# A change to a kernel

A Trainium2 kernel in Tile for eight cores. Each change is traced through the code before it is run; then its result is given, and at the end why.

## The inputs

From the reference program:

~~~python
D_MODEL = 1024
BATCH = 1
SEQ = 512
DEPTH = 1
CHUNK = 64
GMLP_BLOCK = 128
GMLP_WIDTH = D_MODEL
GMLP_GROUPS = 8
GMLP_GROUP_DIM = GMLP_WIDTH // GMLP_GROUPS
MLSTM_HEADS = 4
MLSTM_HEAD_DIM = 256
MLSTM_WIDTH = MLSTM_HEADS * MLSTM_HEAD_DIM
CONV_K = 4
FFN_DIM = 4 * D_MODEL
EPS = 1e-6
OFF_U = 0
OFF_V = OFF_U + GMLP_WIDTH
OFF_Q = OFF_V + GMLP_WIDTH
OFF_K = OFF_Q + MLSTM_WIDTH
OFF_MV = OFF_K + MLSTM_WIDTH
OFF_O = OFF_MV + MLSTM_WIDTH
OFF_I = OFF_O + MLSTM_WIDTH
OFF_F = OFF_I + MLSTM_HEADS
OFF_GA = OFF_F + MLSTM_HEADS
OFF_GB = OFF_GA + D_MODEL
IN_COLS = OFF_GB + D_MODEL
kernel_name = "hybrid_gmlp_mlstm_adaln_block"
_first_inputs = setup_float32
_narrow_inputs = setup_float32
~~~

The reference program's inputs, by name, type and shape, before any split over the cores:

~~~text
x: bfloat16 [1, 512, 1024]
c: bfloat16 [1, 1024]
w_ada: bfloat16 [1, 1024, 6144]
b_ada: bfloat16 [1, 6144]
norm1_g: bfloat16 [1, 1024]
w_in: bfloat16 [1, 1024, 8200]
conv_w: bfloat16 [1, 4, 2048]
conv_b: bfloat16 [1, 2048]
mlstm_gate_b: bfloat16 [1, 2, 4]
gmlp_ln_g: bfloat16 [1, 1024]
gmlp_ln_b: bfloat16 [1, 1024]
gmlp_ws: bfloat16 [1, 8, 128, 128]
gmlp_bs: bfloat16 [1, 8, 128]
mlstm_hn_g: bfloat16 [1, 1024]
w_out: bfloat16 [1, 1024, 1024]
norm2_g: bfloat16 [1, 1024]
w_ff1: bfloat16 [1, 1024, 4096]
w_ff2: bfloat16 [1, 4096, 1024]
final_g: bfloat16 [1024]
~~~

## The kernel

This version passes the check below. Lines that stand in the diff are not repeated here, as marked.

~~~python
import math
import numpy as np
import concourse.bass as bass
from concourse import mybir
from concourse.libnrt import (
    TRN2_NUM_CORES_PER_NODE,
    PhysicalAddress,
    get_dma_mask_from_physical,
    logical_to_physical_core_id,
)
AF = mybir.ActivationFunctionType
OP = mybir.AluOpType
AX = mybir.AxisListType
BF = mybir.dt.bfloat16
F32 = mybir.dt.float32
G8 = [list(range(8))]
EPS = 1e-6
NODE = TRN2_NUM_CORES_PER_NODE
def input_shard_spec():
    ax = ("core_a", "core_b", "hbm")
    return {
        "gmlp_ln_g": (None, ax),
        "gmlp_ln_b": (None, ax),
        "mlstm_hn_g": (None, ax),
        "norm2_g": (None, ax),
        "final_g": (ax,),
        "gmlp_ws": (None, ax, None, None),
        "gmlp_bs": (None, ax, None),
        "w_out": (None, None, ax),
        "w_ff1": (None, None, ax),
        "w_ff2": (None, ax, None),
    }
def kernel(tc, ins, outs):
    nc = tc.nc
    ET = mybir.EngineType
    with (
        tc.sbuf_pool(name="sb", bufs=1) as sb,
        tc.psum_pool(name="ps", bufs=6) as psp,
        tc.psum_pool(name="psl", bufs=1) as psl,
        tc.manual_schedule(engines={ET.PE, ET.Activation, ET.DVE, ET.Pool, ET.SP}),
    ):
        emit(tc, nc, sb, psp, psl, ins, outs[0])
def emit(tc, nc, sb, psp, psl, ins, out):
    V_, S_, P_, G_ = nc.vector, nc.scalar, nc.tensor, nc.gpsimd
    def tile(shape, dt, name):
        return sb.tile(shape, dt, name=name)
    def psf():
        return psp.tile([128, 512], F32, name="pf", tag="ps")
    def psb():
        return psp.tile([128, 1024], BF, name="pb", tag="ps")
    def gather(*pairs):
        with tc.collective(replica_groups=G8, shared_outs=[d for d, _ in pairs], sems=1) as cc:
            inc = 0
            for d, s in pairs:
                inc += cc.remote_dma_broadcast_einops(d, s, remote_sem=cc.sems[0], repeat="R p f -> S p R f")
            cc.wait_inc(cc.sems[0], inc, acquire=[d for d, _ in pairs])
    def all_to_all(dst, src):
        with tc.collective(replica_groups=G8, shared_outs=[dst], sems=1) as cc:
            inc = cc.remote_dma_broadcast_einops(dst, src, remote_sem=cc.sems[0], rearrange="R p S f -> S p R f")
            cc.wait_inc(cc.sems[0], inc, acquire=[dst])
    def pair_exchange(other, mine):
        with tc.collective(replica_groups=G8, shared_outs=[other], sems=2) as cc:
            passed = cc.remote_sem_update_broadcast(cc.sems[1]).ins
            for arm in tc.SwitchCoreId([mybir.EngineType.Pool], n=4 * NODE):
                r = arm.logical % 8
                dst = arm.logical - r + (r ^ 1)
                phys = logical_to_physical_core_id(dst % NODE, arm.node_id_4, trn_type="TRN2")
                pa = PhysicalAddress.from_phys(phys)
                mask = get_dma_mask_from_physical(arm.pa.phys, phys)
                cc.remote_dma(other, mine, remote_sem=cc.sems[0], pid=pa.pnc, routing_id=pa.rid, dma_engine_mask=mask)
                n = bin(mask).count("1")
            cc.wait_inc(cc.sems[0], n, acquire=[other])
            cc.wait_inc(cc.sems[1], passed.remote_sem_inc(), acquire=[other])
    def after(inst, prev):
        tc.add_manual_dep(inst.ins, prev.ins.name, mybir.DependencyInfo(mybir.DependencyClass.Sync, mybir.DependencyReason.DATA), reason="pace loads")
    tab = np.zeros((8, 20), np.float32)
    for r in range(8):
        tab[r, r] = 1.0
        tab[r, 8 + r // 2] = 1.0
        tab[r, 12 + (r // 2) * 2] = 0.5
        tab[r, 12 + (r // 2) * 2 + 1] = 0.5
# ... lines 82 to 135 stand in the diff
    V_.memset(zeros[:], 0.0)
    onesf = tile([128, 128], F32, "onesf")
    V_.memset(onesf[:], 1.0)
    onesb = tile([128, 1], BF, "onesb")
    V_.memset(onesb[:], 1.0)
    ln64 = tile([128, 1], F32, "ln64")
    V_.memset(ln64[:], math.log(64.0))
    halo = [tile([128, 515], BF, f"halo{i}") for i in range(2)]
    for i in range(2):
        V_.memset(halo[i][:, 0:3], 0.0)
# ... lines 146 to 151 stand in the diff
    def misc(n):
        a = used[0]
        used[0] += n
        return pw[:, a:a + n]
    def warm(n, w=256):
        for _ in range(n):
            P_.matmul(pw[:, 0:w], zerob[:, 0:128], zerob[:, 0:w], start=True, stop=True)
    pp = psb()
    P_.transpose(pp[:, 0:8], crow[:, :], ident[0:8, 0:8])
    cf = tile([128, 8], F32, "cf")
    ct = tile([128, 8], F32, "ct")
    cact = tile([128, 8], BF, "cact")
    S_.activation(ct[:], pp[:, 0:8], AF.Tanh, scale=0.5)
    V_.tensor_scalar(cf[:], pp[:, 0:8], 0.5, None, op0=OP.mult)
    V_.scalar_tensor_tensor(cact[:], in0=ct[:], scalar=1.0, in1=cf[:], op0=OP.add, op1=OP.mult)
    ssq = tile([128, 4], F32, "ssq")
    rst = tile([128, 4], F32, "rst")
# ... lines 169 to 175 stand in the diff
    m1s = tile([128, 2], F32, "m1s")
    mod1 = tile([128, 8, 2], F32, "mod1")
    mod1f = mod1[:].rearrange("p r i -> p (r i)")
    A1 = tile([128, 8], F32, "A1")
    def x_sq(b):
        if b == 1:
            V_.scalar_tensor_tensor(junk2[:], in0=xt[b][:], scalar=1.0, in1=xt[b][:], op0=OP.mult, op1=OP.mult, accum_out=ssq[:, b:b + 1])
        else:
            S_.activation(junk[:], xt[b][:], AF.Square, accum_out=ssq[:, b:b + 1])
        G_.tensor_scalar(rst[:, b:b + 1], ssq[:, b:b + 1], 1.0 / 1024, EPS, op0=OP.mult, op1=OP.add)
        G_.tensor_tensor(rst[:, b:b + 1], rst[:, b:b + 1], nhalf[:, 0:1], op=OP.pow)
    def x_sc(b):
# ... lines 188 to 260 stand in the diff
    with nc.allow_low_precision("one-hot selection, exact in bf16"):
        V_.tensor_reduce(wg2[:], wgt[:], axis=AX.X, op=OP.add)
    gbt = tile([128, 2, 4], F32, "gbt")
# ... lines 264 to 286 stand in the diff
        S_.copy(halo[0][:, t0:t0 + 256], p_[:, 0:256])
        V_.tensor_copy(halo[1][:, t0:t0 + 256], p_[:, 256:512])
    mine = [tile([128, 2, 256], BF, f"mine{c}") for c in range(2)]
    other = [tile([128, 2, 256], BF, f"other{c}") for c in range(2)]
    def conv(c):
        p_ = psf()
        t0 = c * 256
        for i in range(2):
            for j in range(4):
                P_.matmul(p_[:, i * 256:(i + 1) * 256], dg[:, i * 4 + j, :], halo[i][:, t0 + j:t0 + j + 256], start=(j == 0), stop=(j == 3))
        return p_
    def silu(c, p_):
        for i in range(2):
# ... lines 300 to 328 stand in the diff
            pnat[c] = psf()
        t0 = (2 * c + b) * 128
        for k in range(8):
            P_.matmul(pnat[c][:, b * 256:(b + 1) * 256], xn[k][:, t0:t0 + 128], wn[:, k, :], start=(k == 0), stop=(k == 7))
    nat(0, 0)
    pab = psf()
# ... lines 335 to 340 stand in the diff
    E = [tile([128, 512 - 128 * b], BF, f"E{b}") for b in range(4)]
    def dmask(c):
        V_.tensor_tensor(dM[:, 2 * c:2 * c + 2, :], Mb[:, c * 256:(c + 1) * 256].rearrange("p (b t) -> p b t", t=128), maskb[:].unsqueeze(1).to_broadcast([128, 2, 128]), op=OP.add)
    def expo(b, t0, t1, masked=False):
# ... lines 345 to 359 stand in the diff
        P_.matmul(pMc[:, b:b + 1], Mb[:, b * 128:(b + 1) * 128], identf[:, 0:1], start=True, stop=True)
    Mc = tile([128, 4], F32, "Mc")
# ... lines 362 to 372 stand in the diff
        todo = []
        for b in range(2 * c + 2):
            t0 = max(b * 128, c * 256)
            todo.append((b, t0, t1 - t0))
        banks = []
        off = 512
        for b, t0, n in todo:
            if off + n > 512:
                banks.append(psf())
                off = 0
            s = banks[-1][:, off:off + n]
            off += n
            tt = t0 - c * 256
            P_.matmul(s, mine[b // 2][:, 1, (b % 2) * 128:(b % 2 + 1) * 128], mine[c][:, 0, tt:tt + n], start=True, stop=False)
            P_.matmul(s, other[b // 2][:, 1, (b % 2) * 128:(b % 2 + 1) * 128], other[c][:, 0, tt:tt + n], start=False, stop=True)
            e0 = t0 - b * 128
            V_.tensor_tensor(P[b][:, e0:e0 + n], s, E[b][:, e0:e0 + n], op=OP.mult)
    pden = misc(4)
    gvn = tile([128, 4, 128], BF, "gvn")
    st = [tile([128, 4, 2], F32, f"st{c}") for c in range(2)]
    sta = [tile([128, 8, 8], F32, f"sta{c}") for c in range(2)]
    bn = tile([128, 8, 6], F32, "bn")
    sq = tile([128, 2, 4], F32, "sqm")
    Dt = tile([128, 4], F32, "Dt")
    def nums(c):
        for b in range(2):
            tb = 2 * c + b
            for s in range(tb + 1):
                P_.matmul(pnum[:, tb * 128:(tb + 1) * 128], P[s][:, (tb - s) * 128:(tb - s + 1) * 128], V[:, s, :], start=(s == 0), stop=(s == tb))
            for s in range(tb + 1):
                P_.matmul(pden[:, tb:tb + 1], P[s][:, (tb - s) * 128:(tb - s + 1) * 128], onesb[:], start=(s == 0), stop=(s == tb))
    def gelu_nat(c):
        S_.activation(gvn[:, 2 * c:2 * c + 2, :], pnat[c][:].rearrange("p (b n) -> p b n", n=256)[:, :, 0:128], AF.Gelu_apprx_tanh)
    def bnstat(c, src, kind):
        for b in range(2):
            j = c * 4 + kind * 2 + b
            V_.bn_stats(bn[:, j, :], src(2 * c + b))
        for b in range(2):
            j = c * 4 + kind * 2 + b
# ... lines 412 to 424 stand in the diff
        tm = tile([128, 8, 8], F32, f"tm{c}")
        V_.tensor_tensor(tm[:], sta[c][:].rearrange("p r f -> p f r"), selw[:], op=OP.mult)
        V_.tensor_reduce(red[c][:].rearrange("p b f -> p (b f)"), tm[:], axis=AX.X, op=OP.add)
        V_.tensor_tensor(rs[c][:], red[c][:, :, 0], red[c][:, :, 0], op=OP.mult)
        V_.tensor_tensor(rs[c][:], red[c][:, :, 1], rs[c][:], op=OP.subtract)
        V_.tensor_tensor(rs[c][:], rs[c][:], epsD[c][:], op=OP.add)
        G_.tensor_tensor(rs[c][:], rs[c][:], nhalf[:], op=OP.pow)
    acts = {}
    def gate(nm, c):
        t0 = c * 256
        p_ = psf()
        for k in range(8):
            P_.matmul(p_[:, 0:256], wcol[nm][:, k, :], xn[k][:, t0:t0 + 256], start=(k == 0), stop=(k == 7))
        a = tile([128, 256], BF, f"{nm}_a{c}")
        if nm == "u":
            S_.activation(a[:], p_[:, 0:256], AF.Gelu_apprx_tanh)
# ... lines 441 to 454 stand in the diff
    P_.transpose(pp3[:, 128:256], wsn[:], ident[:])
    v2 = tile([128, 4], F32, "v2")
    V_.tensor_copy(v2[:], pp3[:, 0:4])
    wsT = tile([128, 128], BF, "wsT")
    V_.tensor_copy(wsT[:], pp3[:, 128:256])
    V_.memset(wsT[64:128, 0:64], 0.0)
    browf = tile([1, 128], F32, "browf")
    V_.tensor_copy(browf[:], brow[:])
# ... lines 463 to 473 stand in the diff
        u1 = tile([128, 256], BF, f"U1{c}")
        V_.tensor_scalar(u1[:], acts["ga", c][:], 0.5, 0.5, op0=OP.mult, op1=OP.add)
        V_.tensor_tensor(u1[:], u1[:], acts["u", c][:], op=OP.mult)
        gt = tile([128, 256], BF, f"Gt{c}")
        g2 = tile([128, 256], BF, f"G2{c}")
        V_.tensor_scalar(gt[:], acts["gb", c][:], 0.5, 0.5, op0=OP.mult, op1=OP.add)
        V_.tensor_scalar(g2[:], acts["o", c][:], 0.5, 0.5, op0=OP.mult, op1=OP.add)
        V_.scalar_tensor_tensor(gt[:], in0=gt[:], scalar=v2[:, 1:2], in1=g2[:], op0=OP.mult, op1=OP.mult)
        U1[c], Gt[c] = u1, gt
    vn = tile([128, 4, 128], BF, "vn")
    hn = tile([128, 4, 128], BF, "hn")
    T2 = tile([128, 128], F32, "T2")
    mgall = [tile([128, 8, 256], BF, f"ma{c}") for c in range(2)]
    def norms(c):
        for b in range(2):
            tb = 2 * c + b
            V_.tensor_scalar(hn[:, tb, :], pnum[:, tb * 128:(tb + 1) * 128], red[c][:, 2 + b, 0:1], rs[c][:, 2 + b:3 + b], op0=OP.subtract, op1=OP.mult)
        for b in range(2):
            tb = 2 * c + b
            V_.tensor_scalar(vn[:, tb, :], gvn[:, tb, :], red[c][:, b, 0:1], rs[c][:, b:b + 1], op0=OP.subtract, op1=OP.mult)
    def mixtr(c):
        phT = psb()
        pmix = psf()
        for b in range(2):
            P_.transpose(phT[:, b * 128:(b + 1) * 128], hn[:, 2 * c + b, :], ident[:])
        for b in range(2):
            P_.matmul(pmix[:, b * 128:(b + 1) * 128], vn[:, 2 * c + b, :], wsT[:], start=True, stop=True)
        return phT, pmix
    def merge(c, phT, pmix):
        m = tile([128, 256], BF, f"m{c}")
        Y = tile([128, 256], BF, f"Y{c}")
# ... lines 505 to 547 stand in the diff
    A2 = tile([128, 1], F32, "A2")
    sh2 = tile([128, 8], BF, "sh2")
    V_.tensor_tensor(tmo[:], mf, sel[:, 0:8].unsqueeze(1).to_broadcast([128, 4, 8]), op=OP.mult)
# ... lines 551 to 558 stand in the diff
    hsall = [tile([128, 8, 2], F32, f"hsall{c}") for c in range(2)]
    def stage_out(c):
        t0 = c * 256
        po = psf()
        for k in range(8):
            P_.matmul(po[:, 0:256], wout[:, k, :], mgall[c][:, k, :], start=(k == 0), stop=(k == 7))
# ... lines 565 to 571 stand in the diff
        for b in range(2):
            P_.matmul(pst[:, b:b + 1], hq[:, b * 128:(b + 1) * 128], onesb[:], start=True, stop=True)
# ... lines 574 to 579 stand in the diff
            P_.matmul(pt[:, b * 128:(b + 1) * 128], hT[:, (2 * c + b) * 128:(2 * c + b + 1) * 128], identf[:], start=True, stop=True)
        S_.copy(hTt[:, 2 * c:2 * c + 2, :], pt[:, 0:256].rearrange("p (b t) -> p b t", t=128))
    def rstd_cols(src, nb, name):
        r = tile([128, nb], F32, name)
        V_.tensor_reduce(r[:], src, axis=AX.X, op=OP.add)
        V_.tensor_scalar(r[:], r[:], 1.0 / 1024, EPS, op0=OP.mult, op1=OP.add)
        G_.tensor_tensor(r[:], r[:], nhalf[:, 0:nb], op=OP.pow)
        return r
    fts = [None, None]
    def stage_ff1(c):
        pff = []
        for f in range(4):
            if f % 2 == 0:
                bank = psf()
            p_ = bank[:, (f % 2) * 256:(f % 2 + 1) * 256]
            for k in range(8):
                P_.matmul(p_, wff1[:, k, f * 128:(f + 1) * 128], hall[c][:, k, :], start=(k == 0), stop=(k == 7))
            pff.append(p_)
            if f == 0:
                r = rstd_cols(hsall[c][:].rearrange("p r b -> p b r"), 2, f"hr{c}")
            if f == 1:
                prb = psf()
                for b in range(2):
                    P_.matmul(prb[:, b * 128:(b + 1) * 128], r[:, b:b + 1].to_broadcast([128, 128]), identf[:], start=True, stop=True)
                rB = tile([128, 256], F32, f"rB{c}")
                S_.copy(rB[:], prb[:, 0:256])
        ft = []
        for f in range(4):
            t1 = tile([128, 256], F32, f"t1{c}{f}")
            t2 = tile([128, 256], BF, f"ft{c}{f}")
            V_.tensor_tensor(t1[:], pff[f], rB[:], op=OP.mult)
            V_.tensor_scalar(t1[:], t1[:], b1[:, f:f + 1], 0.0, op0=OP.add, op1=OP.max)
            S_.activation(t2[:], t1[:], AF.Square)
            ft.append(t2)
        fts[c] = ft
    def ff2_block(b, dst):
        c, tb = b // 2, (b % 2) * 128
        for nh in range(2):
            p_ = psf()
            for f in range(4):
                P_.matmul(p_[:], fts[c][f][:, tb:tb + 128], wff2[:, f, nh * 512:(nh + 1) * 512], start=(f == 0), stop=(f == 3))
            o = dst[:, nh * 4:(nh + 1) * 4, :]
            if nh == 0:
                S_.copy(o, p_[:].rearrange("p (s n) -> p s n", n=128))
            else:
                V_.tensor_copy(o, p_[:].rearrange("p (s n) -> p s n", n=128))
    oall = {}
    osall = {}
    def stage_red(bs, fa):
        nb = len(bs)
        p_ = psf()
        for k in range(8):
            P_.matmul(p_[:, 0:nb * 128], ident[:], fa[:, k, :], start=(k == 0), stop=(k == 7))
        y = tile([128, nb * 128], BF, f"y{bs[0]}")
        h2 = tile([128, nb, 128], F32, f"h2{bs[0]}")
        s = tile([128, nb], F32, f"os{bs[0]}")
        hj = tile([128, 128], F32, f"hj{bs[0]}")
        V_.tensor_tensor(h2[:], p_[:, 0:nb * 128].rearrange("p (b n) -> p b n", n=128), g2B.unsqueeze(1).to_broadcast([128, nb, 128]), op=OP.mult)
        V_.tensor_tensor(h2[:], h2[:], hTt[:, bs[0]:bs[0] + nb, :], op=OP.add)
        for i in range(nb):
            S_.activation(hj[:], h2[:, i, :], AF.Square, accum_out=s[:, i:i + 1])
        V_.tensor_tensor(y[:].rearrange("p (b n) -> p b n", n=128), h2[:], fgB.unsqueeze(1).to_broadcast([128, nb, 128]), op=OP.mult)
        oa = tile([128, 8, nb * 128], BF, f"oa{bs[0]}")
        osa = tile([128, 8, nb], F32, f"osa{bs[0]}")
        gather((oa[:], y[:]), (osa[:], s[:]))
        return oa, osa
    def stage_fin(bs, oa, osa):
        nb = len(bs)
        r = rstd_cols(osa[:].rearrange("p r b -> p b r"), nb, f"or{bs[0]}")
        for i in range(nb):
# ... lines 650 to 664 stand in the diff
    gf = tile([128, 2, 128], F32, "gf")
# ... lines 666 to 671 stand in the diff
    fs01 = tile([128, 8, 2, 128], BF, "fs01")
    ff2_block(0, fs01[:, :, 0, :])
    ff2_block(1, fs01[:, :, 1, :])
    fa01 = tile([128, 8, 256], BF, "fa01")
    all_to_all(fa01[:], fs01[:].rearrange("p s b n -> p s (b n)"))
    stage_ff1(1)
    o01 = stage_red([0, 1], fa01)
    fs, fa = {}, {}
    for b in (2, 3):
        fs[b] = tile([128, 8, 128], BF, f"fs{b}")
        fa[b] = tile([128, 8, 128], BF, f"fa{b}")
        ff2_block(b, fs[b][:])
        all_to_all(fa[b][:], fs[b][:])
    stage_fin([0, 1], *o01)
    o2 = stage_red([2], fa[2])
    o3 = stage_red([3], fa[3])
    stage_fin([2], *o2)
    stage_fin([3], *o3)
~~~

## The check

Each version is built for the chip and then run in the instruction-level simulator with its race detector on. The run must end, and the outputs must be finite and agree with the reference within bounds. A version can fail by a data race, a semaphore race, a deadlock, NaN or inf, wrong values, a read of memory that it has not written, or a refusal by the build. The simulator fills memory that was never written with NaN and refuses most reads of bytes that still belong to an earlier tile. Tile gives a tile its slot at its first write; tiles of one tag take their slots in the order in which the code first writes them, while other ready work may be reordered; a deadlock over slots is found when the kernel is built. The race detector takes semaphore waits and drains, with what follows from them, as order. Queue order serves between TensorE's matmuls and transposes, except in the row-tile case below; on another engine it does not order a compute instruction's write after an earlier compute instruction's read, whatever the distance. It also counts as data races, when nothing orders them, two engines on one PSUM bank and 32-partition quadrant, reads included; two matmuls from different row tiles of one tiling mode into one bank and quadrant; and two Pool instructions in which different Q7 cores both read or both write the same 16 partitions, the cores being counted from each operand's start partition. A wait on an engine's compute instruction covers its earlier compute instructions. Most reads of SBUF or PSUM bytes last written under another tensor's name are refused, padding included.

## Change 1, to the kernel above

~~~diff
--- before.py
+++ after.py
@@ -82,54 +82,61 @@
     dtab = nc.inline_tensor(tab, name="seltab")
     crow = tile([8, 128], BF, "crow")
     pk1 = tile([14, 128], BF, "pk1")
+    pk3 = tile([4, 128], BF, "pk3")
+    gb8 = tile([128, 8], BF, "gb8")
+    wsn = tile([128, 128], BF, "wsn")
+    brow = tile([1, 128], BF, "brow")
+    bsrow = tile([1, 128], BF, "bsrow")
     xt = [tile([128, 1024], BF, f"xt{b}") for b in range(4)]
-    dma, adma = nc.sync.dma_start, nc.scalar.dma_start
+    dma, adma, gdma = nc.sync.dma_start, nc.scalar.dma_start, nc.gpsimd.dma_start
     def xload(eng, b):
         eng(out=xt[b][:], in_=ins["x"][0, b * 128:(b + 1) * 128, :])
     xload(dma, 0)
+    xload(adma, 1)
+    gdma(out=crow[:], in_=ins["c"][0].rearrange("(k p) -> k p", p=128))
     xload(dma, 2)
-    adma(out=crow[:], in_=ins["c"][0].rearrange("(k p) -> k p", p=128))
-    xload(adma, 1)
     xload(adma, 3)
-    adma(out=pk1[6:14, :], in_=ins["norm1_g"][0].rearrange("(k p) -> k p", p=128))
     pid = nc.sync.partition_id()
     wada_v = ins["w_ada"][0].rearrange("(k p) n -> p k n", p=128)
     win_v = ins["w_in"][0].rearrange("(k p) n -> p k n", p=128)
     wada1 = tile([128, 8, 256], BF, "wada1")
     dma(out=wada1[:], in_=wada_v[:, :, bass.ds(pid * 256, 256)])
     dma(out=pk1[0:2, :], in_=ins["b_ada"][0, bass.ds(pid * 256, 256)].rearrange("(k p) -> k p", p=128))
-    dma(out=pk1[2:6, :], in_=ins["b_ada"][0, bass.ds(pid * 512 + 2048, 512)].rearrange("(k p) -> k p", p=128))
     sel = tile([128, 20], F32, "sel")
-    dma(out=sel[:], in_=dtab[bass.ds(pid, 1), :].to_broadcast([128, 20]))
     pkc = tile([10, 128], BF, "pkc")
-    dma(out=pkc[0:8, :], in_=ins["conv_w"][0].rearrange("j (a n) -> j a n", a=2)[:, :, bass.ds(pid * 128, 128)])
-    dma(out=pkc[8:10, :], in_=ins["conv_b"][0].rearrange("(a n) -> a n", a=2)[:, bass.ds(pid * 128, 128)])
     wg8 = tile([128, 8, 8], BF, "wg8")
-    dma(out=wg8[:], in_=win_v[:, :, 6144:6152])
-    gb8 = tile([128, 8], BF, "gb8")
-    dma(out=gb8[:], in_=ins["mlstm_gate_b"][:, :, :].rearrange("a b c -> a (b c)").to_broadcast([128, 8]))
     wcol = {}
     def colw(nm, off):
         w = tile([128, 8, 128], BF, f"w_{nm}")
         wcol[nm] = w
         return w[:], win_v[:, :, bass.ds(pid * 128 + off, 128)]
+    dma(out=pkc[0:8, :], in_=ins["conv_w"][0].rearrange("j (a n) -> j a n", a=2)[:, :, bass.ds(pid * 128, 128)])
+    dma(out=pkc[8:10, :], in_=ins["conv_b"][0].rearrange("(a n) -> a n", a=2)[:, bass.ds(pid * 128, 128)])
     o_, i_ = colw("q", 2048)
     dma(out=o_, in_=i_)
+    dma(out=sel[:], in_=dtab[bass.ds(pid, 1), :].to_broadcast([128, 20]))
+    dma(out=wg8[:], in_=win_v[:, :, 6144:6152])
+    wko, wki = colw("k", 3072)
+    dma(out=wko[:, 0:4, :], in_=wki[:, 0:4, :])
     identf = tile([128, 128], F32, "identf")
     G_.memset(identf[:], 1.0)
     G_.affine_select(out=identf[:], in_=identf[:], compare_op=OP.is_equal, fill=0.0, base=0, pattern=[[-1, 128]], channel_multiplier=1)
+    gdma(out=pk1[6:14, :], in_=ins["norm1_g"][0].rearrange("(k p) -> k p", p=128))
+    gdma(out=gb8[:], in_=ins["mlstm_gate_b"][:, :, :].rearrange("a b c -> a (b c)").to_broadcast([128, 8]))
     triu = tile([128, 128], F32, "triu")
     G_.memset(triu[:], 1.0)
     G_.affine_select(out=triu[:], in_=triu[:], compare_op=OP.is_ge, fill=0.0, base=0, pattern=[[1, 128]], channel_multiplier=-1)
     maskb = tile([128, 128], F32, "maskb")
     G_.memset(maskb[:], 0.0)
     G_.affine_select(out=maskb[:], in_=maskb[:], compare_op=OP.is_ge, fill=1e30, base=0, pattern=[[1, 128]], channel_multiplier=-1)
+    nhalf = tile([128, 4], F32, "nhalf")
+    V_.memset(nhalf[:], -0.5)
     zerob = tile([128, 512], BF, "zerob")
     V_.memset(zerob[:], 0.0)
-    nhalf = tile([128, 4], F32, "nhalf")
-    V_.memset(nhalf[:], -0.5)
     dummy = tile([128, 4], F32, "dummy")
-    S_.activation(dummy[:], nhalf[:], AF.Tanh)
+    def preload(func):
+        S_.activation(dummy[:], nhalf[:], func)
+    preload(AF.Tanh)
     ident = tile([128, 128], BF, "ident")
     V_.tensor_copy(ident[:], identf[:])
     zeros = tile([128, 512], F32, "zeros")
@@ -146,6 +153,10 @@
     epsD = [tile([128, 4], F32, f"epsD{c}") for c in range(2)]
     for c in range(2):
         V_.memset(epsD[c][:], EPS)
+    spx = tile([128, 4], F32, "spx")
+    V_.memset(spx[:, 0:1], 0.0)
+    selw = tile([128, 8, 8], F32, "selw")
+    V_.memset(selw[:, 0:4, :], 0.125)
     pw = psl.tile([128, 512], F32, name="pw")
     pnum = psl.tile([128, 512], F32, name="pnum")
     used = [256]
@@ -169,7 +180,8 @@
     junk = tile([128, 1024], BF, "junk")
     junk2 = tile([128, 1024], BF, "junk2")
     xs = [tile([128, 1024], BF, f"xs{b}") for b in range(4)]
-    pxT = [psb() for _ in range(4)]
+    pxT = [psb() for _ in range(5)]
+    xT = [pxT[j][:, o * 512:(o + 1) * 512] for j, o in ((0, 0), (0, 1), (1, 0), (1, 1), (2, 0), (2, 1), (3, 0), (4, 0))]
     v1 = tile([128, 14], F32, "v1")
     vC = tile([128, 10], F32, "vC")
     cbh = tile([128, 2], F32, "cbh")
@@ -188,73 +200,50 @@
         V_.tensor_scalar(xs[b][:], xt[b][:], rst[:, b:b + 1], None, op0=OP.mult)
     def x_tr(b):
         for k in range(8):
-            P_.transpose(pxT[k // 2][:, (k % 2) * 512 + b * 128:(k % 2) * 512 + (b + 1) * 128], xs[b][:, k * 128:(k + 1) * 128], ident[:])
+            P_.transpose(xT[k][:, b * 128:(b + 1) * 128], xs[b][:, k * 128:(k + 1) * 128], ident[:])
     for b in range(4):
         x_sq(b)
+    gdma(out=pk3[0:1, :], in_=ins["gmlp_ln_g"][:, :])
+    gdma(out=pk3[1:2, :], in_=ins["mlstm_hn_g"][:, :])
+    gdma(out=pk3[2:3, :], in_=ins["norm2_g"][:, :])
+    gdma(out=pk3[3:4, :], in_=ins["final_g"][:].unsqueeze(0))
+    pm = misc(2)
+    warm(12)
     x_sc(0)
     x_sc(1)
-    x_sc(2)
-    x_sc(3)
-    warm(14)
     x_tr(0)
     warm(2)
     x_tr(1)
     warm(2)
-    x_tr(2)
     P_.transpose(pp[:, 16:30], pk1[:, :], ident[0:14, 0:14])
     P_.transpose(pp[:, 32:42], pkc[:, :], ident[0:10, 0:10])
     V_.tensor_copy(v1[:], pp[:, 16:30])
-    V_.tensor_copy(vC[:], pp[:, 32:42])
-    pm = misc(2)
+    x_sc(2)
     for i in range(2):
         for k in range(8):
             P_.matmul(pm[:, i:i + 1], wada1[:, k, i * 128:(i + 1) * 128], cact[:, k:k + 1], start=(k == 0), stop=(k == 7))
     i_m1s = V_.tensor_tensor(m1s[:], pm, v1[:, 0:2], op=OP.add)
     gather((mod1[:], m1s[:]))
+    x_sc(3)
+    x_tr(2)
+    warm(2)
     x_tr(3)
-    warm(4)
+    warm(8)
+    V_.tensor_copy(vC[:], pp[:, 32:42])
     V_.tensor_scalar(cbh[:], vC[:, 8:10], 0.5, None, op0=OP.mult)
     dg = tile([128, 8, 128], BF, "dg")
     for a in range(2):
         for j in range(4):
             G_.tensor_scalar(dg[:, a * 4 + j, :], ident[:], vC[:, j * 2 + a:j * 2 + a + 1], None, op0=OP.mult)
-    loads = [i_m1s]
-    def load(o, i, lag=None):
-        d = dma(out=o, in_=i)
-        if lag is not None:
-            after(d, loads[-lag])
-        loads.append(d)
-        return d
-    load(*colw("k", 3072), 1)
+    after(dma(out=wko[:, 4:8, :], in_=wki[:, 4:8, :]), i_m1s)
     wn = tile([128, 8, 256], BF, "wn")
-    load(wn[:, :, 128:256], win_v[:, :, bass.ds(pid * 128 + 4096, 128)])
-    load(wn[:, :, 0:128], win_v[:, :, bass.ds(pid * 128 + 1024, 128)], 2)
-    pk3 = tile([4, 128], BF, "pk3")
-    dma(out=pk3[0:1, :], in_=ins["gmlp_ln_g"][:, :])
-    dma(out=pk3[1:2, :], in_=ins["mlstm_hn_g"][:, :])
-    dma(out=pk3[2:3, :], in_=ins["norm2_g"][:, :])
-    dma(out=pk3[3:4, :], in_=ins["final_g"][:].unsqueeze(0))
-    wsn = tile([128, 128], BF, "wsn")
-    brow = tile([1, 128], BF, "brow")
-    bsrow = tile([1, 128], BF, "bsrow")
-    dma(out=wsn[:], in_=ins["gmlp_ws"][0, 0])
-    dma(out=brow[:], in_=ins["gmlp_ln_b"][:, :])
-    dma(out=bsrow[:], in_=ins["gmlp_bs"][0])
-    for nm, off in (("u", 0), ("ga", 6152), ("gb", 7176), ("o", 5120)):
-        load(*colw(nm, off), 2)
-    xo = tile([128, 4, 128], BF, "xo")
-    load(xo[:], ins["x"][0].rearrange("(b p) d -> p b d", p=128)[:, :, bass.ds(pid * 128, 128)], 2)
-    wada2 = tile([128, 8, 512], BF, "wada2")
-    for q in range(4):
-        load(wada2[:, 2 * q:2 * q + 2, :], wada_v[:, 2 * q:2 * q + 2, bass.ds(pid * 512 + 2048, 512)], 2)
-    wout = tile([128, 8, 128], BF, "wout")
-    load(wout[:], ins["w_out"][0].rearrange("(k p) n -> p k n", p=128), 2)
-    wff1 = tile([128, 8, 512], BF, "wff1")
-    for q in range(4):
-        load(wff1[:, 2 * q:2 * q + 2, :], ins["w_ff1"][0].rearrange("(k p) n -> p k n", p=128)[:, 2 * q:2 * q + 2, :], 2)
-    wff2 = tile([128, 4, 1024], BF, "wff2")
-    for q in range(4):
-        load(wff2[:, q, :], ins["w_ff2"][0, q * 128:(q + 1) * 128, :], 2)
+    dma(out=wn[:, :, 128:256], in_=win_v[:, :, bass.ds(pid * 128 + 4096, 128)])
+    dma(out=wn[:, :, 0:128], in_=win_v[:, :, bass.ds(pid * 128 + 1024, 128)])
+    gdma(out=wsn[:], in_=ins["gmlp_ws"][0, 0])
+    gdma(out=brow[:], in_=ins["gmlp_ln_b"][:, :])
+    gdma(out=bsrow[:], in_=ins["gmlp_bs"][0])
+    o_, i_ = colw("u", 0)
+    dma(out=o_, in_=i_)
     wgt = tile([128, 16, 4], F32, "wgt")
     wg2 = tile([128, 16], BF, "wg2")
     V_.tensor_tensor(wgt[:], wg8[:].rearrange("p k (g h) -> p (k g) h", h=4), sel[:, 8:12].unsqueeze(1).to_broadcast([128, 16, 4]), op=OP.mult)
@@ -264,23 +253,24 @@
     gb2 = tile([128, 2], F32, "gb2")
     V_.tensor_tensor(gbt[:], gb8[:].rearrange("p (g h) -> p g h", h=4), sel[:, 8:12].unsqueeze(1).to_broadcast([128, 2, 4]), op=OP.mult)
     V_.tensor_reduce(gb2[:], gbt[:], axis=AX.X, op=OP.add)
-    selw = tile([128, 8, 8], F32, "selw")
-    V_.memset(selw[:, 0:4, :], 0.125)
     V_.tensor_copy(selw[:, 4:8, :], sel[:, 12:20].unsqueeze(1).to_broadcast([128, 4, 8]))
     V_.scalar_tensor_tensor(A1[:], in0=mod1f[:, 8:16], scalar=1.0, in1=v1[:, 6:14], op0=OP.add, op1=OP.mult)
     xn = [tile([128, 512], BF, f"xn{k}") for k in range(8)]
-    for k in range(8):
-        src = pxT[k // 2][:, (k % 2) * 512:(k % 2 + 1) * 512]
-        if k % 3 != 1:
-            V_.tensor_scalar(xn[k][:], src, A1[:, k:k + 1], mod1f[:, k:k + 1], op0=OP.mult, op1=OP.add)
+    order = [0, 2, 1, 4, 3, 5, 7, 6]
+    for k in order:
+        if k in (2, 3, 7):
+            S_.activation(xn[k][:], xT[k], AF.Identity, bias=mod1f[:, k:k + 1], scale=A1[:, k:k + 1])
         else:
-            S_.activation(xn[k][:], src, AF.Identity, bias=mod1f[:, k:k + 1], scale=A1[:, k:k + 1])
-    def qkproj(c):
+            V_.tensor_scalar(xn[k][:], xT[k], A1[:, k:k + 1], mod1f[:, k:k + 1], op0=OP.mult, op1=OP.add)
+    preload(AF.Softplus)
+    def qkproj(c, fill=0):
         p_ = psf()
         t0 = c * 256
-        for i, nm in enumerate("qk"):
-            for k in range(8):
-                P_.matmul(p_[:, i * 256:(i + 1) * 256], wcol[nm][:, k, :], xn[k][:, t0:t0 + 256], start=(k == 0), stop=(k == 7))
+        for j, k in enumerate(order):
+            for i, nm in enumerate("qk"):
+                P_.matmul(p_[:, i * 256:(i + 1) * 256], wcol[nm][:, k, :], xn[k][:, t0:t0 + 256], start=(j == 0), stop=(j == 7))
+            if j < 7:
+                warm(fill)
         return p_
     def halos(c, p_):
         t0 = 3 + c * 256
@@ -300,29 +290,42 @@
             th = tile([128, 256], F32, f"th{c}{i}")
             S_.activation(th[:], p_[:, i * 256:(i + 1) * 256], AF.Tanh, scale=0.5, bias=cbh[:, i:i + 1])
             V_.tensor_scalar(th[:], th[:], 1.0, None, op0=OP.add)
-            V_.scalar_tensor_tensor(mine[c][:, i, :], in0=p_[:, i * 256:(i + 1) * 256], scalar=vC[:, 8 + i:9 + i], in1=th[:], op0=OP.add, op1=OP.mult)
+            last = V_.scalar_tensor_tensor(mine[c][:, i, :], in0=p_[:, i * 256:(i + 1) * 256], scalar=vC[:, 8 + i:9 + i], in1=th[:], op0=OP.add, op1=OP.mult)
         pair_exchange(other[c][:], mine[c][:])
-    pq0 = qkproj(0)
-    halos(0, pq0)
+        return last
+    pq0 = qkproj(0, 1)
     pg = misc(8)
     for b in range(4):
         for k in range(8):
             P_.matmul(pg[:, b * 2:b * 2 + 2], xn[k][:, b * 128:(b + 1) * 128], wg2[:, 2 * k:2 * k + 2], start=(k == 0), stop=(k == 7))
+    halos(0, pq0)
     gv = tile([128, 4, 2], F32, "gv")
     V_.tensor_tensor(gv[:], pg.rearrange("p (b g) -> p b g", g=2), gb2[:].unsqueeze(1).to_broadcast([128, 4, 2]), op=OP.add)
     sp = tile([128, 4], F32, "sp")
     S_.activation(sp[:], gv[:, :, 1], AF.Softplus, scale=-1.0)
+    preload(AF.Exp)
     pc0 = conv(0)
     pF = misc(4)
-    for j in range(4):
-        P_.matmul(pF[:, j:j + 1], triu[:], sp[:, j:j + 1], start=True, stop=(j == 0))
-        for jp in range(j):
-            P_.matmul(pF[:, j:j + 1], onesf[:], sp[:, jp:jp + 1], start=False, stop=(jp == j - 1))
+    P_.matmul(pF, triu[:], sp[:], start=True, stop=False)
+    V_.tensor_tensor_scan(spx[:, 1:4], sp[:, 0:3], zeros[:, 0:3], 0.0, OP.add, OP.add)
+    P_.matmul(pF, onesf[:], spx[:], start=False, stop=True)
     Fn = tile([128, 4], F32, "Fn")
     ac = tile([128, 4], F32, "ac")
     V_.tensor_copy(Fn[:], pF)
     V_.tensor_tensor(ac[:], gv[:, :, 0], Fn[:], op=OP.add)
-    silu(0, pc0)
+    i_ex0 = silu(0, pc0)
+    def load_after(inst, *pairs):
+        for i, (o, src) in enumerate(pairs):
+            d = dma(out=o, in_=src)
+            if i == 0:
+                after(d, inst)
+    wada2 = tile([128, 8, 512], BF, "wada2")
+    a2 = [(wada2[:, 4 * q:4 * q + 4, :], wada_v[:, 4 * q:4 * q + 4, bass.ds(pid * 512 + 2048, 512)]) for q in range(2)]
+    wout = tile([128, 8, 128], BF, "wout")
+    wff1 = tile([128, 8, 512], BF, "wff1")
+    wff2 = tile([128, 4, 1024], BF, "wff2")
+    xo = tile([128, 4, 128], BF, "xo")
+    load_after(i_ex0, colw("ga", 6152), colw("gb", 7176), colw("o", 5120), a2[0])
     pnat = [None, None]
     def nat(c, b):
         if b == 0:
@@ -335,6 +338,7 @@
     for b in range(4):
         P_.matmul(pab[:, b * 128:(b + 1) * 128], ac[:, b:b + 1].to_broadcast([128, 128]), identf[:], start=True, stop=True)
     nat(0, 1)
+    pq1 = qkproj(1)
     Mb = tile([128, 512], F32, "Mb")
     V_.tensor_tensor_scan(Mb[:], pab[:], zeros[:], 0.0, OP.max, OP.max)
     dM = tile([128, 4, 128], F32, "dM")
@@ -345,15 +349,13 @@
         src = dM[:, b, :] if masked else Mb[:, t0:t1]
         S_.activation(E[b][:, t0 - b * 128:t1 - b * 128], src, AF.Exp, scale=-1.0, bias=ac[:, b:b + 1])
     dmask(0)
-    dmask(1)
-    expo(0, 128, 512)
+    expo(0, 128, 256)
     expo(0, 0, 128, True)
     expo(1, 128, 256, True)
-    pq1 = qkproj(1)
-    halos(1, pq1)
     V = tile([128, 4, 128], BF, "V")
     def vcopy(c):
         V_.tensor_copy(V[:, 2 * c:2 * c + 2, :], pnat[c][:].rearrange("p (b n) -> p b n", n=256)[:, :, 128:256])
+    dmask(1)
     vcopy(0)
     pMc = misc(4)
     for b in range(4):
@@ -362,11 +364,13 @@
     V_.tensor_tensor(Mc[:], pMc, Fn[:], op=OP.subtract)
     sm = tile([128, 4], F32, "sm")
     S_.activation(sm[:], Mc[:], AF.Exp, scale=-1.0, bias=ln64[:, 0:1])
+    expo(0, 256, 512)
     expo(1, 256, 512)
     expo(2, 384, 512)
     expo(2, 256, 384, True)
     expo(3, 384, 512, True)
-    pc1 = conv(1)
+    halos(1, pq1)
+    preload(AF.Gelu_apprx_tanh)
     P = [tile([128, 512 - 128 * b], BF, f"P{b}") for b in range(4)]
     def scores(c):
         t1 = (c + 1) * 256
@@ -412,13 +416,14 @@
             V_.bn_aggr(st[c][:, kind * 2 + b, :], bn[:, j, :])
     def stat_send(c):
         V_.tensor_tensor(sq[:, c, :], st[c][:, :, 0], st[c][:, :, 0], op=OP.mult)
-        V_.tensor_tensor(st[c][:, :, 1], st[c][:, :, 1], sq[:, c, :], op=OP.add)
+        done = V_.tensor_tensor(st[c][:, :, 1], st[c][:, :, 1], sq[:, c, :], op=OP.add)
         gather((sta[c][:], st[c][:].rearrange("p b f -> p (b f)")))
         d = pden[:, 2 * c:2 * c + 2]
         D = Dt[:, 2 * c:2 * c + 2]
         V_.scalar_tensor_tensor(D, in0=d, scalar=-1.0, in1=sm[:, 2 * c:2 * c + 2], op0=OP.mult, op1=OP.max)
         V_.tensor_tensor(D, d, D, op=OP.max)
         V_.scalar_tensor_tensor(epsD[c][:, 2:4], in0=D, scalar=EPS, in1=D, op0=OP.mult, op1=OP.mult)
+        return done
     red = [tile([128, 4, 2], F32, f"red{c}") for c in range(2)]
     rs = [tile([128, 4], F32, f"rs{c}") for c in range(2)]
     def stat_use(c):
@@ -441,14 +446,20 @@
         else:
             S_.activation(a[:], p_[:, 0:256], AF.Tanh, scale=0.5)
         acts[nm, c] = a
+    head_src = lambda tb: pnum[:, tb * 128:(tb + 1) * 128]
+    gelu_src = lambda tb: gvn[:, tb, :]
     scores(0)
+    gelu_nat(0)
+    pc1 = conv(1)
+    nums(0)
+    bnstat(0, gelu_src, 0)
     silu(1, pc1)
-    gelu_nat(0)
     gate("u", 0)
-    nums(0)
-    bnstat(0, lambda tb: pnum[:, tb * 128:(tb + 1) * 128], 1)
-    bnstat(0, lambda tb: gvn[:, tb, :], 0)
-    stat_send(0)
+    bnstat(0, head_src, 1)
+    i_st0 = stat_send(0)
+    load_after(i_st0, a2[1], (wout[:], ins["w_out"][0].rearrange("(k p) n -> p k n", p=128)),
+               (xo[:], ins["x"][0].rearrange("(b p) d -> p b d", p=128)[:, :, bass.ds(pid * 128, 128)]),
+               (pk1[2:6, :], ins["b_ada"][0, bass.ds(pid * 512 + 2048, 512)].rearrange("(k p) -> k p", p=128)))
     gate("ga", 0)
     pp3 = psb()
     P_.transpose(pp3[:, 0:4], pk3[:, :], ident[0:4, 0:4])
@@ -463,11 +474,13 @@
     bsrowf = tile([1, 128], F32, "bsrowf")
     V_.tensor_copy(bsrowf[:], bsrow[:])
     gate("gb", 0)
-    gate("o", 0)
     pr = psf()
     P_.matmul(pr[0:1, 0:128], onesb[:], wsT[:], start=True, stop=True)
     rrow = tile([1, 128], F32, "rrow")
     V_.tensor_copy(rrow[:], pr[0:1, 0:128])
+    gate("o", 0)
+    P_.matmul(pr[:, 128:256], browf[:], rrow[:], start=True, stop=False)
+    P_.matmul(pr[:, 128:256], onesf[0:1, :], bsrowf[:], start=False, stop=True)
     U1 = [None, None]
     Gt = [None, None]
     def premerge(c):
@@ -505,43 +518,44 @@
         V_.tensor_tensor(m[:], phT[:, 0:256], Gt[c][:], op=OP.mult)
         V_.scalar_tensor_tensor(Y[:].rearrange("p (b t) -> p b t", t=128), in0=pmix[:, 0:256].rearrange("p (b t) -> p b t", t=128), scalar=v2[:, 0:1], in1=T2[:].unsqueeze(1).to_broadcast([128, 2, 128]), op0=OP.mult, op1=OP.add)
         V_.tensor_tensor(Y[:], Y[:], U1[c][:], op=OP.mult)
-        V_.tensor_tensor(m[:], m[:], Y[:], op=OP.add)
+        done = V_.tensor_tensor(m[:], m[:], Y[:], op=OP.add)
         gather((mgall[c][:], m[:]))
+        return done
+    stat_use(0)
+    V_.tensor_copy(T2[:], pr[:, 128:256])
     premerge(0)
-    stat_use(0)
     nat(1, 0)
-    P_.matmul(pr[:, 128:256], browf[:], rrow[:], start=True, stop=False)
-    P_.matmul(pr[:, 128:256], onesf[0:1, :], bsrowf[:], start=False, stop=True)
-    V_.tensor_copy(T2[:], pr[:, 128:256])
+    nat(1, 1)
     norms(0)
-    nat(1, 1)
+    h0 = mixtr(0)
     gelu_nat(1)
-    vcopy(1)
+    S_.copy(V[:, 2:4, :], pnat[1][:].rearrange("p (b n) -> p b n", n=256)[:, :, 128:256])
+    i_m0 = merge(0, *h0)
+    load_after(i_m0, *[(wff1[:, 4 * q:4 * q + 4, :], ins["w_ff1"][0].rearrange("(k p) n -> p k n", p=128)[:, 4 * q:4 * q + 4, :]) for q in range(2)])
     scores(1)
-    h0 = mixtr(0)
-    merge(0, *h0)
-    gate("u", 1)
-    nums(1)
-    bnstat(1, lambda tb: gvn[:, tb, :], 0)
-    bnstat(1, lambda tb: pnum[:, tb * 128:(tb + 1) * 128], 1)
-    stat_send(1)
-    gate("ga", 1)
     pm2 = misc(4)
+    pb2 = psb()
+    P_.transpose(pb2[:, 0:14], pk1[:, :], ident[0:14, 0:14])
     for i in range(4):
         for k in range(8):
             P_.matmul(pm2[:, i:i + 1], wada2[:, k, i * 128:(i + 1) * 128], cact[:, k:k + 1], start=(k == 0), stop=(k == 7))
+    v12 = tile([128, 4], F32, "v12")
+    V_.tensor_copy(v12[:], pb2[:, 2:6])
     m2s = tile([128, 4], F32, "m2s")
-    V_.tensor_tensor(m2s[:], pm2, v1[:, 2:6], op=OP.add)
+    V_.tensor_tensor(m2s[:], pm2, v12[:], op=OP.add)
     mod2 = tile([128, 8, 4], F32, "mod2")
     gather((mod2[:], m2s[:]))
-    gate("gb", 1)
-    gate("o", 1)
+    nums(1)
+    bnstat(1, gelu_src, 0)
+    bnstat(1, head_src, 1)
+    stat_send(1)
+    gate("u", 1)
+    gate("ga", 1)
     pxo = psb()
     for b in range(4):
         P_.transpose(pxo[:, b * 128:(b + 1) * 128], xo[:, b, :], ident[:])
     xoT = tile([128, 512], F32, "xoT")
     S_.copy(xoT[:], pxo[:, 0:512])
-    premerge(1)
     mf = mod2[:].rearrange("p r i -> p (r i)").rearrange("p (a r) -> p a r", r=8)
     tmo = tile([128, 4, 8], F32, "tmo")
     own = tile([128, 4], F32, "own")
@@ -551,8 +565,6 @@
     V_.tensor_reduce(own[:], tmo[:], axis=AX.X, op=OP.add)
     V_.scalar_tensor_tensor(A2[:], in0=own[:, 2:3], scalar=1.0, in1=v2[:, 2:3], op0=OP.add, op1=OP.mult)
     V_.tensor_copy(sh2[:], mf[:, 1, :])
-    stat_use(1)
-    norms(1)
     hT = tile([128, 512], F32, "hT")
     hTt = tile([128, 4, 128], F32, "hTt")
     hall = [tile([128, 8, 256], BF, f"hall{c}") for c in range(2)]
@@ -565,7 +577,7 @@
         h = hT[:, t0:t0 + 256]
         V_.scalar_tensor_tensor(h, in0=po[:, 0:256], scalar=own[:, 0:1], in1=xoT[:, t0:t0 + 256], op0=OP.mult, op1=OP.add)
         hA = tile([128, 256], BF, f"hA{c}")
-        V_.tensor_scalar(hA[:], h, A2[:, 0:1], None, op0=OP.mult)
+        done = V_.tensor_scalar(hA[:], h, A2[:, 0:1], None, op0=OP.mult)
         hq = tile([128, 256], BF, f"hq{c}")
         S_.activation(hq[:], h, AF.Square)
         pst = misc(2)
@@ -574,6 +586,7 @@
         s = tile([128, 2], F32, f"hs{c}")
         V_.tensor_copy(s[:], pst)
         gather((hall[c][:], hA[:]), (hsall[c][:], s[:]))
+        return done
     def residual(c):
         pt = psf()
         for b in range(2):
@@ -650,15 +663,21 @@
             ot = tile([128, 8, 128], BF, f"ot{bs[i]}")
             V_.tensor_scalar(ot[:], oa[:, :, i * 128:(i + 1) * 128], r[:, i:i + 1], None, op0=OP.mult)
             dma(out=out[0, bs[i] * 128:(bs[i] + 1) * 128, :], in_=ot[:].rearrange("p r n -> p (r n)"))
+    i_hA0 = stage_out(0)
+    load_after(i_hA0, *[(wff2[:, 2 * q:2 * q + 2, :], ins["w_ff2"][0, q * 256:(q + 1) * 256, :].rearrange("(a p) n -> p a n", p=128)) for q in range(2)])
+    stat_use(1)
+    gate("gb", 1)
+    gate("o", 1)
+    premerge(1)
+    norms(1)
     pb1 = misc(4)
     for f in range(4):
         for k in range(8):
             P_.matmul(pb1[:, f:f + 1], wff1[:, k, f * 128:(f + 1) * 128], sh2[:, k:k + 1], start=(k == 0), stop=(k == 7))
     b1 = tile([128, 4], F32, "b1")
-    V_.tensor_copy(b1[:], pb1)
     h1 = mixtr(1)
     merge(1, *h1)
-    stage_out(0)
+    V_.tensor_copy(b1[:], pb1)
     pgf = psf()
     P_.matmul(pgf[:, 0:128], own[:, 3:4].to_broadcast([128, 128]), identf[:], start=True, stop=True)
     P_.matmul(pgf[:, 128:256], v2[:, 3:4].to_broadcast([128, 128]), identf[:], start=True, stop=True)
@@ -666,6 +685,7 @@
     S_.copy(gf[:].rearrange("p a n -> p (a n)"), pgf[:, 0:256])
     g2B, fgB = gf[:, 0, :], gf[:, 1, :]
     residual(0)
+    warm(8)
     stage_ff1(0)
     stage_out(1)
     residual(1)
~~~

### Trace

1. The hunks in order, without judgement.
- Loads: `pk3`, `gb8`, `wsn`, `brow`, `bsrow` are declared early. Small loads move to the Pool queue (`gdma`). `w_k` is split 0:4 and 4:8. The early load of `pk1[2:6, :]` goes away.
- `preload(func)` writes `dummy`. `spx` and `selw` are set early.
- `pxT` grows from 4 to 5 tiles of tag "ps", and `xT` maps k to a half bank.
- The `x_tr`, `warm`, `v1`, `vC` order changes. The paced `load` chain becomes `after` and later `load_after`.
- `xn` follows `order`. `qkproj` swaps its loops and adds `warm(fill)`.
- `silu`, `stat_send`, `merge`, `stage_out` return an instruction.
- `pF` becomes two matmuls with `spx`.
- `wada2`, `wout`, `wff1`, `wff2`, `xo` load later, and `pk1[2:6, :]` loads after `i_st0`.
- Expo, halo, conv, score, gate and norm calls move. `pb2`/`v12` are a second transpose of `pk1`. `stage_out(0)` moves ahead of chunk 1's gates.

2. Load hunk. The `gdma` sources contain no `pid`; all `pid` sources stay on `dma`, which is `nc.sync`, where `pid` was read. `wko` is written as 0:4 and 4:8, so all eight k slices have a writer before `qkproj`. No cast is involved, as each pair keeps its dtype. This closes except for `pk1`.

3. Who writes the 14 rows of `pk1`, and when? Rows 0:2 come from `dma(out=pk1[0:2, :]...)`. Rows 6:14 come from `gdma(out=pk1[6:14, :]...)`. Rows 2:6 now come only from the last pair of `load_after(i_st0, ...)`. The first reader is `P_.transpose(pp[:, 16:30], pk1[:, :], ident[0:14, 0:14])`, which takes all 14 partitions. No memset of `pk1` appears, and the tile is declared inside the diff.

4. Could the late load precede that transpose on some schedule? Its SP queue position is behind the load waiting on `i_st0`. That instruction is chunk 0's `st[c][:, :, 1]` sum, which needs `bn` of `pnum` and `gvn`. Those need `xn`, which needs `A1`, which needs `v1[:, 6:14]`, which is copied from the transpose's output. So the write depends on the read, and rows 2:6 are unwritten at the read in every schedule. The pool has `bufs=1` and `pk1` has its own name, so the four rows hold the NaN fill. Columns 18:22 of `pp` then carry it, and `V_.tensor_copy(v1[:], pp[:, 16:30])` reads them.

5. Would it be harmless because `v1[:, 2:6]` has no later user? `m1s` takes `v1[:, 0:2]` and `A1` takes `v1[:, 6:14]`; the second-half modulation uses `v12`. If the transpose passes elements unmixed, the values in use stay clean. But the check counts the read itself, or the NaN on the way, as a failure. The operand is read in full, so this suspicion leads to a failure.

6. `xT`: entries (0,0),(0,1),(1,0),(1,1),(2,0),(2,1),(3,0),(4,0). k=0,1 share pxT[0] and are both read by VectorE. k=2,3 share pxT[1] and are both read by ScalarE. k=4,5 share pxT[2], VectorE; k=6 is alone, VectorE; k=7 is alone, ScalarE. No bank has two reading engines.

7. Slots of tag "ps": `pp` plus five `pxT` fill all 6. The seventh tile is `pq0`, and `pp` ends at the `vC` copy, before it. `pc0`, `pnat[0]`, `pab`, `pq1` and the bank of `scores(0)` then take the five `pxT` slots, released by the `xn` reads. `pc1` takes `pq0`'s slot after `halos(0)`. `gate("u", 0)` can take `pc0`'s after `silu(0)`. Each freeing reader is written earlier than the new tile and waits on nothing later. No cycle shows.

8. `qkproj`: the loop is `for j, k in enumerate(order): for i, nm in enumerate("qk")` with `start=(j == 0)`. Trip j=0, i=0 writes columns 0:256 with start. Trip j=0, i=1 writes columns 256:512 of the same F32 [128, 512] tile, which is one 2 KiB bank, again with start. Does the second start disturb q? The Trainium skill on PSUM says a first matmul clears the written bits of the whole bank over the quadrants it writes, leaving the data. Trip j=1 (k=2), i=0 has start False, finds q's bits clear and overwrites, so the k=0 term of q is lost. Trips j=2..7 add normally. The k projection is started last in the bank and stays whole.

9. So q lacks one eighth of its contraction, in both `qkproj(0, 1)` and `qkproj(1)`. On a chip `halo[0]`, `mine`, the scores and the head outputs are then finite and wrong. `warm(fill)` writes `pw`, another bank, so it is no factor. This is a second certain fault, met after that of step 3.

10. `pF`: `triu` times `sp` with start, then `onesf` times `spx` without start, over the same four columns. `spx[:, 0:1]` is memset to zero and 1:4 are written by the scan of `sp[:, 0:3]`, an exclusive prefix sum. Nothing else is issued on TensorE between the two matmuls, so the bits set by the first are kept. This closes.

11. `preload`: it writes `dummy` from `nhalf`, which holds -0.5. Tanh, Softplus, Exp and Gelu are finite there, and `dummy` has no reader.

12. `load_after`: it puts an edge only on the first load of a group, and SP issues the rest behind it. The tiles are fresh with one name each, so no reuse needs guarding. The `wff2` source `(a p) n -> p a n` gives row 256q+128a+p in slot 2q+a, matching the old layout. `pb2` reads `pk1` after the rows 2:6 load, and Tile orders that read after the write. That later read is sound; the first is not.

13. Late moves: `pr[:, 128:256]` is written after `rrow` and copied to `T2` before `merge(0)`. `V[:, 2:4, :]` is written by ScalarE before `scores(1)` and `nums(1)`. `b1` is copied before `stage_ff1(0)`. `own`, `A2` and `xoT` precede `stage_out(0)`. These close.

14. Weighing: two faults are certain on every schedule. The first met is the transpose of all of `pk1` while rows 2:6 have no writer. The overlapping accumulation groups in `qkproj` would give wrong values on a chip. The forecast is a read of never-written memory at the first `pk1` transpose; a simulator that reports it through its NaN fill would name it as NaN instead.

Verdict before the run: it reads memory that it has not written, or goes out of bounds (chance of passing: 3 in 100).

### Result

The version produced NaN or inf.

~~~text
concourse.bass_interp.WorkerFailure: Worker process crashed during simulation: 1 (exit code 1), 2 (exit code 1), 3 (exit code 1), 4 (exit code 1), 5 (exit code 1), 6 (exit code 1), 7 (exit code 1), 8 (exit code 1)
Worker 1 raised bass_rust.NonfiniteError: pb_180 has 512 nan elements, 28.57142857142857%
(The other workers' errors are in this exception's `raised`, and on stderr.)
~~~

## Why change 1 failed

Another version passed the same check. Against the failing version:

~~~diff
--- before.py
+++ after.py
@@ -81,7 +81,8 @@
         tab[r, 12 + (r // 2) * 2 + 1] = 0.5
     dtab = nc.inline_tensor(tab, name="seltab")
     crow = tile([8, 128], BF, "crow")
-    pk1 = tile([14, 128], BF, "pk1")
+    pk1 = tile([10, 128], BF, "pk1")
+    pk2 = tile([4, 128], BF, "pk2")
     pk3 = tile([4, 128], BF, "pk3")
     gb8 = tile([128, 8], BF, "gb8")
     wsn = tile([128, 128], BF, "wsn")
@@ -121,7 +122,7 @@
     identf = tile([128, 128], F32, "identf")
     G_.memset(identf[:], 1.0)
     G_.affine_select(out=identf[:], in_=identf[:], compare_op=OP.is_equal, fill=0.0, base=0, pattern=[[-1, 128]], channel_multiplier=1)
-    gdma(out=pk1[6:14, :], in_=ins["norm1_g"][0].rearrange("(k p) -> k p", p=128))
+    gdma(out=pk1[2:10, :], in_=ins["norm1_g"][0].rearrange("(k p) -> k p", p=128))
     gdma(out=gb8[:], in_=ins["mlstm_gate_b"][:, :, :].rearrange("a b c -> a (b c)").to_broadcast([128, 8]))
     triu = tile([128, 128], F32, "triu")
     G_.memset(triu[:], 1.0)
@@ -182,7 +183,7 @@
     xs = [tile([128, 1024], BF, f"xs{b}") for b in range(4)]
     pxT = [psb() for _ in range(5)]
     xT = [pxT[j][:, o * 512:(o + 1) * 512] for j, o in ((0, 0), (0, 1), (1, 0), (1, 1), (2, 0), (2, 1), (3, 0), (4, 0))]
-    v1 = tile([128, 14], F32, "v1")
+    v1 = tile([128, 10], F32, "v1")
     vC = tile([128, 10], F32, "vC")
     cbh = tile([128, 2], F32, "cbh")
     m1s = tile([128, 2], F32, "m1s")
@@ -215,9 +216,9 @@
     warm(2)
     x_tr(1)
     warm(2)
-    P_.transpose(pp[:, 16:30], pk1[:, :], ident[0:14, 0:14])
+    P_.transpose(pp[:, 16:26], pk1[:, :], ident[0:10, 0:10])
     P_.transpose(pp[:, 32:42], pkc[:, :], ident[0:10, 0:10])
-    V_.tensor_copy(v1[:], pp[:, 16:30])
+    V_.tensor_copy(v1[:], pp[:, 16:26])
     x_sc(2)
     for i in range(2):
         for k in range(8):
@@ -254,7 +255,7 @@
     V_.tensor_tensor(gbt[:], gb8[:].rearrange("p (g h) -> p g h", h=4), sel[:, 8:12].unsqueeze(1).to_broadcast([128, 2, 4]), op=OP.mult)
     V_.tensor_reduce(gb2[:], gbt[:], axis=AX.X, op=OP.add)
     V_.tensor_copy(selw[:, 4:8, :], sel[:, 12:20].unsqueeze(1).to_broadcast([128, 4, 8]))
-    V_.scalar_tensor_tensor(A1[:], in0=mod1f[:, 8:16], scalar=1.0, in1=v1[:, 6:14], op0=OP.add, op1=OP.mult)
+    V_.scalar_tensor_tensor(A1[:], in0=mod1f[:, 8:16], scalar=1.0, in1=v1[:, 2:10], op0=OP.add, op1=OP.mult)
     xn = [tile([128, 512], BF, f"xn{k}") for k in range(8)]
     order = [0, 2, 1, 4, 3, 5, 7, 6]
     for k in order:
@@ -268,7 +269,7 @@
         t0 = c * 256
         for j, k in enumerate(order):
             for i, nm in enumerate("qk"):
-                P_.matmul(p_[:, i * 256:(i + 1) * 256], wcol[nm][:, k, :], xn[k][:, t0:t0 + 256], start=(j == 0), stop=(j == 7))
+                P_.matmul(p_[:, i * 256:(i + 1) * 256], wcol[nm][:, k, :], xn[k][:, t0:t0 + 256], start=(j == 0 and i == 0), stop=(j == 7 and i == 1))
             if j < 7:
                 warm(fill)
         return p_
@@ -459,7 +460,7 @@
     i_st0 = stat_send(0)
     load_after(i_st0, a2[1], (wout[:], ins["w_out"][0].rearrange("(k p) n -> p k n", p=128)),
                (xo[:], ins["x"][0].rearrange("(b p) d -> p b d", p=128)[:, :, bass.ds(pid * 128, 128)]),
-               (pk1[2:6, :], ins["b_ada"][0, bass.ds(pid * 512 + 2048, 512)].rearrange("(k p) -> k p", p=128)))
+               (pk2[:], ins["b_ada"][0, bass.ds(pid * 512 + 2048, 512)].rearrange("(k p) -> k p", p=128)))
     gate("ga", 0)
     pp3 = psb()
     P_.transpose(pp3[:, 0:4], pk3[:, :], ident[0:4, 0:4])
@@ -535,12 +536,12 @@
     scores(1)
     pm2 = misc(4)
     pb2 = psb()
-    P_.transpose(pb2[:, 0:14], pk1[:, :], ident[0:14, 0:14])
+    P_.transpose(pb2[:, 0:4], pk2[:, :], ident[0:4, 0:4])
     for i in range(4):
         for k in range(8):
             P_.matmul(pm2[:, i:i + 1], wada2[:, k, i * 128:(i + 1) * 128], cact[:, k:k + 1], start=(k == 0), stop=(k == 7))
     v12 = tile([128, 4], F32, "v12")
-    V_.tensor_copy(v12[:], pb2[:, 2:6])
+    V_.tensor_copy(v12[:], pb2[:, 0:4])
     m2s = tile([128, 4], F32, "m2s")
     V_.tensor_tensor(m2s[:], pm2, v12[:], op=OP.add)
     mod2 = tile([128, 8, 4], F32, "mod2")
~~~

The message fits the first transpose of `pk1`; the later one, into `pb2`, reads after rows 2:6 are loaded. 512 is 128 × 4 and 28.57% is 4/14, so a [128, 14] output has four NaN columns. `P_.transpose(pp[:, 16:30], pk1[:, :], ident[0:14, 0:14])` writes such an output from all 14 rows.

The change drops the early `dma(out=pk1[2:6, :]...)` and loads those rows only in `load_after(i_st0, ...)`. That load waits on chunk 0's statistics, which need `xn`, hence `A1`, hence `v1`, copied from this transpose. So rows 2:6 hold the NaN fill at the read in every order. The kernel before the change loaded them early, and Tile ordered the transpose after that load.

The deciding rule is the check's: unwritten memory is NaN, and the message shows the NaN elements of `pb_180` being refused.

The repair gives `pk1` ten rows, all written before the transpose, and moves the late bias to `pk2` with its own transpose. That cures the read.

The NaN columns land in `v1[:, 2:6]`, which nothing reads: `m1s` takes 0:2, `A1` takes 6:14, and `v12` comes from the later `pb2`. On a chip rows 2:6 would hold leftover bytes; if its transpose passes elements unmixed, as the simulator's does, they reach no result and only the checker objects to this fault.

The trace in hindsight. Steps 3 and 4 decided it: the cause is the real one, and step 14 allowed that it could be named as NaN. The message does name it so, not as the "read of never-written memory" in step 14's forecast.

Step 5's open condition, "if the transpose passes elements unmixed", is settled for the simulator: exactly 4 of 14 columns are NaN.

Two side remarks are inexact, without effect on the forecast. Step 1 says that `stage_out(0)` moves ahead of chunk 1's gates, but only `gate("gb", 1)` and `gate("o", 1)` now follow it; the "u" and "ga" gates still stand before it. Step 12 calls the tiles of `load_after` fresh, but `pk1` is not: its first transpose has already read it, and Tile orders the late load after that read.

The second fault of steps 8 and 9 is not in the passing version: it sets `start=(j == 0 and i == 0)`, so q's bits are not cleared by k's start. By the Trainium skill on PSUM, the failing version's second start would lose the k=0 term of q, and on a chip that would be a real error; not run, since the NaN stopped it first.

To carry over. When part of a packed tile's load is moved later, check every earlier instruction that reads the whole tile, even if the results from the moved rows are unused there. When loops over two accumulation groups in one PSUM bank are interleaved, recheck which matmul may carry the start flag.
